# A change to a kernel

A Trainium2 kernel in Tile. Each change is traced through the code before it is run; then its result is given, and at the end why.

## The inputs

From the reference program:

~~~python
D_MODEL = 1024
BATCH = 1
SEQ = 4096
DEPTH = 1
HEAD_DIM = 64
GROUP_W = D_MODEL // 4
HEADS_PER_MIXER = GROUP_W // HEAD_DIM
MIX_W = 4 * GROUP_W
NORM_EPS = 1e-6
GDN_CONV = 4
GDN_CHUNK = 64
SGU_CHUNK = 128
SGU_LN_EPS = 1e-5
SC_CONV = 3
RW_DECAY_LORA = 64
RW_AAA_LORA = 64
RW_GATE_LORA = 128
RW_GN_EPS = 64e-5
RW_IN_W = 3 * GROUP_W + RW_DECAY_LORA + RW_AAA_LORA + RW_GATE_LORA
IN_SIZES = (3 * GROUP_W, GROUP_W, HEADS_PER_MIXER, HEADS_PER_MIXER, GROUP_W, GROUP_W,
            GROUP_W, GROUP_W, GROUP_W, RW_IN_W)
IN_W = sum(IN_SIZES)
N_GROUPS = 8
EXPERTS_PER_GROUP = 8
N_EXPERTS = N_GROUPS * EXPERTS_PER_GROUP
TOP_K = 2
D_EXPERT = 256
MOE_BLOCK = 128
kernel_name = "hybrid_headgroup_gdn_sgu_conv_rwkv7_hmoe"
F32 = jnp.float32
~~~

The reference program's inputs, by name, type and shape:

~~~text
x: float32 [1, 4096, 1024]
c: float32 [1, 1024]
ada_w: float32 [1, 1024, 6144]
ada_b: float32 [1, 6144]
mix_norm_g: float32 [1, 1024]
ffn_norm_g: float32 [1, 1024]
w_in: float32 [1, 1024, 3336]
w_out: float32 [1, 1024, 1024]
gdn_conv_w: float32 [1, 4, 768]
gdn_a_log: float32 [1, 4]
gdn_dt_bias: float32 [1, 4]
gdn_norm_g: float32 [1, 64]
sgu_ln_g: float32 [1, 256]
sgu_ln_b: float32 [1, 256]
sgu_w: float32 [1, 4, 128, 128]
sgu_b: float32 [1, 4, 128]
sc_conv_w: float32 [1, 3, 256]
rw_mu: float32 [1, 1024]
rw_w0: float32 [1, 256]
rw_w_up: float32 [1, 64, 256]
rw_a0: float32 [1, 256]
rw_a_up: float32 [1, 64, 256]
rw_g_up: float32 [1, 128, 256]
rw_k_k: float32 [1, 256]
rw_k_a: float32 [1, 256]
rw_r_k: float32 [1, 4, 64]
rw_gn_g: float32 [1, 256]
rw_gn_b: float32 [1, 256]
moe_w_group: float32 [1, 1024, 8]
moe_b_group: float32 [1, 8]
moe_w_router: float32 [1, 1024, 64]
moe_b_router: float32 [1, 64]
moe_w_gate: float32 [1, 64, 1024, 256]
moe_w_up: float32 [1, 64, 1024, 256]
moe_w_down: float32 [1, 64, 256, 1024]
final_norm_g: float32 [1024]
~~~

## The kernel

This version passes the check below. Parts that the changes do not touch are left out, as marked.

~~~python
import heapq
import math
from contextlib import ExitStack, nullcontext
import concourse.bass as bass
import concourse.tile as tile
from concourse import mybir
F32 = mybir.dt.float32
F32R = mybir.dt.float32r
BF = mybir.dt.bfloat16
I32 = mybir.dt.int32
U32 = mybir.dt.uint32
AF = mybir.ActivationFunctionType
# ... lines 13 to 16 left out
D = 1024
KT = 8
TB = 512
TM = 256
CH = 64
CB = TM // CH
DN = 2 * 2 * CB * 65 * CH
XN = 2 * 2 * CB * 2 * 32 * 32
HALF = [slice(0, 64), slice(64, 128)]
# ... lines 26 to 29 left out
def tp(tc, name, bufs=1, **k):
# ... lines 31 to 33 left out
class Trunk:
# ... lines 35 to 74 left out
    def act(self, out, in_, func, bias=0.0, scale=1.0, accum_out=None):
# ... lines 76 to 79 left out
        if func not in CHEAP and self.act_load is not None:
            ins = getattr(i, "ins", i)
            self.tc.add_manual_dep(ins, self.act_load.name, NOSYNC, reason="table order")
            self.act_cur.append(ins)
        return i
    def consts(self):
        nc, A = self.nc, self.A
        cp = self.cp = self.ctx.enter_context(tp(self.tc, "cp", 1))
        self.dram = self.ctx.enter_context(self.tc.tile_pool(name="dram", bufs=1, space=DRAM))
        def aff(name, shape, fill, keep, tests):
            t = cp.tile(shape, F32, name=name)
            nc.gpsimd.memset(t, keep)
            for pattern, base, cm, op in tests:
                nc.gpsimd.affine_select(t, t, pattern=pattern, compare_op=op, fill=fill, base=base,
                                        channel_multiplier=cm)
            return t
        self.ident = aff("ident", [128, 128], 0.0, 1.0, [([[1, 128]], 0, -1, ALU.is_equal)])
        self.tri2 = cp.tile([128, 128], F32, name="tri2")
        nc.vector.memset(self.tri2, 0.0)
        for s in HALF:
            nc.vector.memset(self.tri2[s, s], 1.0)
        self.sum2 = cp.tile([128, 128], F32R, name="sum2")
        nc.vector.tensor_copy(self.sum2, self.tri2)
        nc.gpsimd.affine_select(self.tri2, self.tri2, pattern=[[1, 128]], compare_op=ALU.is_ge, fill=0.0,
                                base=0, channel_multiplier=-1)
        self.eps = {}
    def parts(self, pool, x, bufs):
        hi, lo = (pool.tile([128, 512], F32R, name="sum" + n, tag="sumh", bufs=bufs) for n in "hl")
        x = x.rearrange("p h t -> p (h t)")
        self.act(hi, x, AF.Copy)
        self.nc.vector.tensor_tensor(lo, x, hi.bitcast(F32), op=ALU.subtract)
        return hi, lo
    def sums(self, ps, x):
        for i in range(2):
            self.nc.tensor.matmul(ps.rearrange("p h t -> p (h t)"), self.sum2, x[i], start=not i, stop=bool(i))
    def const_col(self, v):
        if v not in self.eps:
            t = self.cp.tile([128, 1], F32, name=f"cc{len(self.eps)}")
            self.nc.vector.memset(t, v)
            self.eps[v] = t
        return self.eps[v]
    def col(self, pool, src, n, name):
        t = pool.tile([128, n], F32, name=name)
        self.nc.sync.dma_start(t, src.rearrange("(n p) -> p n", p=128))
        return t
    def row(self, pool, src, n, name):
        t = pool.tile([128, n], F32, name=name)
        self.nc.sync.dma_start(t, bass.AP(tensor=src.tensor, offset=src.offset, ap=[[0, 128], [1, n]]))
        return t
    def rsqrt_small(self, pool, x, eps, scale, tag):
        nc = self.nc
        shape = list(x.shape)
        v = pool.tile(shape, F32, name=tag + "v", tag=tag + "v")
        nc.vector.tensor_scalar(v, x, scale, eps, op0=ALU.mult, op1=ALU.add)
        r = pool.tile(shape, F32, name=tag + "r", tag=tag + "r")
        self.use_set(LNEXP)
        self.act(r, v, AF.Ln)
        self.act(r, r, AF.Exp, scale=-0.5)
        t = pool.tile(shape, F32, name=tag + "t", tag=tag + "t")
        nc.vector.tensor_tensor(t, r, r, op=ALU.mult)
        nc.vector.tensor_tensor(t, t, v, op=ALU.mult)
        nc.vector.tensor_scalar(t, t, -0.5, 1.5, op0=ALU.mult, op1=ALU.add)
        nc.vector.tensor_tensor(r, r, t, op=ALU.mult)
        return r
    def ada_begin(self, pool, psum, ptag):
        nc, A = self.nc, self.A
        self.cact = self.cp.tile([128, KT], F32, name="cact")
        nc.sync.dma_start(self.cact, A["c"].rearrange("o (k p) -> p (o k)", p=128))
        self.use_set(SILU)
        self.act(self.cact, self.cact, AF.Silu)
        self.one_c = self.cp.tile([128, 1], F32, name="one_c")
        nc.vector.memset(self.one_c, 1.0)
        v = pool.tile([128, 128], F32, name="adav", tag="jk")
        nc.sync.dma_start(v[0:2 * KT], A["ada_b"][0, 0:2 * D].rearrange("(n p) -> n p", p=128))
        nc.sync.dma_start(v[2 * KT:3 * KT], A["mix_norm_g"][0].rearrange("(n p) -> n p", p=128))
        ps = psum.tile([128, 512], F32, name="adap", tag=ptag)
        nc.tensor.transpose(ps[:, :3 * KT], v[0:3 * KT], self.ident[0:3 * KT, 0:3 * KT])
        self.adab = pool.tile([128, 3 * KT], F32, name="adab")
        nc.vector.tensor_copy(self.adab, ps[:, :3 * KT])
        self.modd = self.dram.tile([6, D], F32, name="modd")
    def ada_step(self, pool, j, k, hp=None):
        nc, A = self.nc, self.A
        V = nc.vector
        if k == 0:
            self.ada_acc = pool.tile([128, D], F32, name="adaa", tag="adaa", bufs=2)
        m = 512 if hp else D
        for c in range(0, D, m):
            w = hp.tile([128, m], F32R, name="adaw", tag="hsl").bitcast(F32) if hp else pool.tile([128, m], F32, name="adaw", tag="hx", bufs=6)
            nc.sync.dma_start(w, A["ada_w"][0, k * 128:k * 128 + 128, j * D + c:j * D + c + m])
            acc = self.ada_acc[:, c:c + m]
            if k == 0:
# ... lines 171 to 184 stand in the diff
                              row[0:1].rearrange("o (q k) -> o q k", k=KT))
        else:
            nc.sync.dma_start(self.modd[j:j + 1], row[0:1])
    def mod_row(self, pool, j):
        t = pool.tile([128, D], F32, name=f"modr{j}")
        self.nc.sync.dma_start(t, self.modd[j][None, :].to_broadcast([128, D]))
        return t
    def h_setup(self, pool, hp, psum, ptag):
        nc = self.nc
        mod = self.cp.tile([128, 2, KT], F32, name="mod")
        for j in range(2):
            for k in range(KT):
                self.ada_step(pool, j, k, hp)
            ps = psum.tile([128, 512], F32, name="adap", tag=ptag)
            for q in range(KT):
                nc.tensor.matmul(ps[:, q:q + 1], self.ada_acc[:, q * 128:q * 128 + 128], self.one_c, start=True, stop=True)
            nc.vector.tensor_tensor(mod[:, j, :], ps[:, 0:KT], self.adab[:, j * KT:j * KT + KT], op=ALU.add)
        self.hsh, self.hsc = mod[:, 0, :], mod[:, 1, :]
        nc.vector.scalar_tensor_tensor(self.hsc, self.hsc, 1.0, self.adab[:, 2 * KT:], op0=ALU.add, op1=ALU.mult)
        self.hs_hi = self.dram.tile([self.NT, KT, 128, TB], F32, name="hs_hi")
        self.hs_lo = self.dram.tile([self.NT, KT, 128, TB], F32, name="hs_lo")
    def h_rows(self, pool, t):
        nc, A = self.nc, self.A
        x = A["x"][0]
        ss = pool.tile([128, 4], F32, name="hss", tag="hss", bufs=2)
        xs = []
        for q in range(4):
            xt = pool.tile([128, D], F32, name="hx", tag="hx", bufs=6)
            r0 = t * TB + q * 128
            nc.sync.dma_start(xt, x[r0:r0 + 128, :])
            jk = pool.tile([128, D], BF, name="hjk", tag="jk")
            self.act(jk, xt, AF.Square, accum_out=ss[:, q:q + 1])
            xs.append(xt)
        return xs, ss
    def h_norm(self, pool, xs, ss):
        r = self.rsqrt_small(pool, ss, 1e-6, 1.0 / D, "hr")
        for q in range(4):
            self.nc.vector.tensor_scalar(xs[q], xs[q], r[:, q:q + 1], None, op0=ALU.mult)
    def h_make(self, pool, hp, psum, ptag, t, xs, h):
        nc = self.nc
        for k in range(KT):
            ps = psum.tile([128, 512], F32, name="hps", tag=ptag)
            for q in range(4):
                nc.tensor.transpose(ps[:, q * 128:(q + 1) * 128], xs[q][:, k * 128:(k + 1) * 128], self.ident)
            f = pool.tile([128, TB], F32, name="hf", tag="hf", bufs=2)
            self.act(f, ps, AF.Identity, bias=self.hsh[:, k:k + 1], scale=self.hsc[:, k:k + 1])
            hi = hp.tile([128, TB], F32R, name="hhi", tag="hsl")
            nc.vector.tensor_copy(hi, f)
            lo = hp.tile([128, TB], F32R, name="hlo", tag="hsl")
            nc.vector.tensor_tensor(lo, f, hi.bitcast(F32), op=ALU.subtract)
            nc.gpsimd.dma_start(self.hs_hi[t, k], hi.bitcast(F32))
            self.h_ins = nc.gpsimd.dma_start(self.hs_lo[t, k], lo.bitcast(F32)).ins
            h[0].append(hi)
            h[1].append(lo)
            yield
    def h_load(self, hp, t, go=lambda f: f()):
        n = TB // TM
        s = slice((t % n) * TM, (t % n) * TM + TM)
        xs = [hp.tile([128, KT, TM], F32R, name=nm, tag=nm) for nm in ("hhi", "hlo")]
        for k in range(0, KT, 2):
            for x, src in zip(xs, (self.hs_hi, self.hs_lo)):
                go(lambda x=x, src=src, k=k: self.nc.sync.dma_start(
                    x[:, k:k + 2, :].bitcast(F32), src[t // n, k:k + 2, :, s].rearrange("k p t -> p k t")))
        return [[x[:, k, :] for k in range(KT)] for x in xs]
    def h_next(self, hp, t, gen):
        loads = []
        if t + 1 < len(self.seq) and t + 1 != self.S // TM:
            self.hl.append(self.h_load(hp, self.seq[t + 1], loads.append))
        for i, x in enumerate(gen):
            if i >= 9 and i % 2 and loads:
                loads.pop(0)()
            yield x
        for f in loads:
            f()
    def fill_load(self, i, names, wp, hp, raw):
        yield from self.conv_load(names, wp, raw)
        if self.seq[self.S // TM:]:
            self.hl.append(self.h_load(hp, self.conv_at[i]))
        yield
    def h_raw(self, hp):
# ... lines 265 to 270 left out
    def w_tiles(self, pool, n, name):
        w = []
        for g in range((n + 255) // 256):
            m = min(n - 256 * g, 256)
            w.append([pool.tile([128, KT, m], F32R, name=f"{name}{g}{x}") for x in ("h", "l")])
# ... lines 276 to 314 left out
    def inv_setup(self, pool):
# ... lines 316 to 319 left out
        for i in range(2):
# ... lines 321 to 323 left out
            self.xds.append(xd)
# ... lines 325 to 331 left out
        for i in range(2):
            self.xb.append(pool.tile([128, 2 * CB, CH], F32, name=f"xb{i}"))
# ... lines 334 to 346 left out
        with self.tc.high_priority(offset=PRI):
# ... lines 348 to 416 left out
    def rwkv_setup(self, wp, hp, pool):
# ... lines 418 to 426 left out
        self.w0 = self.row(pool, A["rw_w0"][0], 256, "w0")
# ... lines 428 to 446 left out
        for n in ("rw_gn_g", "rw_gn_b"):
# ... lines 448 to 450 left out
            self.gn.append(x)
# ... lines 452 to 460 left out
        for i in range(2):
            dp = pool.tile([128, 2, CB, CH + 1], F32, name=f"rdp{i}")
            nc.vector.memset(dp[:, :, :, 0:1], 1.0)
            self.rdp.append(dp)
# ... lines 465 to 473 left out
        self.act(dst, ps, AF.Copy, scale=self.omu[:, c:c + 1])
# ... lines 475 to 511 left out
        ps = P()
# ... lines 513 to 523 left out
        ps = P()
# ... lines 525 to 552 left out
        ps = P()
        self.sums(ps, parts)
        rs = T("rrs")
        self.act(rs, ps, AF.Ln, bias=self.const_col(1e-12))
# ... lines 557 to 563 left out
        ps = P()
# ... lines 565 to 571 left out
        self.act(di, ps, AF.Exp, scale=-1.0)
# ... lines 573 to 587 left out
        ps = P()
# ... lines 589 to 595 left out
    def rwkv_gram(self, pool, psum, t):
# ... lines 597 to 602 left out
        for c in range(CB):
            pgs = [psum.tile([128, 2, 2, CH], F32, name="pg", tag="pg") for _ in HALF]
            for hp in range(2):
                for pg, rows in zip(pgs, HALF):
                    nc.tensor.matmul(pg[:, hp].rearrange("p a t -> p (a t)"),
                                     st["L"][rows, hp, c].rearrange("p a t -> p (a t)"),
                                     st["R"][rows, hp, c].rearrange("p a t -> p (a t)"), start=True, stop=True)
            for par in range(2):
                nc.vector.tensor_tensor(g4[c][:, :, par], pgs[par],
                                        self.gmask[:, None].to_broadcast([128, 2, 2, CH]), op=ALU.mult)
                rows = HALF[par]
                nc.vector.tensor_copy(N[rows, c], g4[c][rows, :, par, 0, :])
# ... lines 615 to 617 left out
        for c in range(CB):
            dc = st["dc"][:, :, c - 1] if c else self.sts[t - 1]["dc"][:, :, CB - 1] if t else None
            for par in range(2):
                rows = HALF[par]
                a = g4[c][rows, :, par, 0, :]
                if dc is None:
                    nc.gpsimd.tensor_copy(a, R[rows, :, c, 0, :])
                else:
                    nc.gpsimd.tensor_tensor(a, R[rows, :, c, 0, :], dc[rows, :, None].to_broadcast([64, 2, CH]), op=ALU.mult)
# ... lines 627 to 670 left out
            py = psum.tile([128, 2, 64], F32, name="py", tag="py")
# ... lines 672 to 740 left out
        ps = psum.tile([128, CB, 2, CH], F32, name="pbig", tag="inv")
# ... lines 742 to 748 left out
        ps = psum.tile([128, 2, TM], F32, name="pbig", tag="inv")
# ... lines 750 to 779 left out
    def first_setup(self, wp, pool, rawp, psum, ptag):
        nc, A = self.nc, self.A
        self.mix_setup(pool, 6, 2)
        self.lng = self.row(pool, A["sgu_ln_g"][0], 256, "lng")
        self.lnb = self.row(pool, A["sgu_ln_b"][0], 256, "lnb")
# ... lines 785 to 794 left out
        ps = psum.tile([128, 4, 128], F32, name="wsp", tag=ptag)
# ... lines 796 to 803 left out
        self.alog = self.row(self.cp, A["gdn_a_log"][0], 4, "alog")
        self.dtb = self.row(self.cp, A["gdn_dt_bias"][0], 4, "dtb")
        self.gab = self.cp.tile([128, self.S // 128, 8], F32, name="gab")
    def first_tile(self, pool, psum, t, h, norm, make):
# ... lines 808 to 817 left out
        for s in range(4):
# ... lines 819 to 831 left out
            vf.append(g)
        us = []
        for hp in range(2):
# ... lines 835 to 838 left out
            us.append(u)
        r = self.rsqrt_small(pool, mv[:, :, 1], 1e-5, 1.0, "fr")
        norm()
# ... lines 842 to 846 left out
        for c in range(2):
            ps = P()
            for _ in self.project_g(ps, self.f_x, h, c * 128):
                if c and not has_conv:
                    next(make, 0), next(make, 0)
            d = T(f"fx{c}", 1)
            self.rwkv_shift(d, ps, c)
            xx.append(d)
# ... lines 855 to 868 left out
        if has_conv:
            lora()
            P1 = lambda: P()[:, None, :]
            for hp in range(2):
                n = 0
                for _ in self.short_conv(T, P1, self.f_c, h, slice(hp, hp + 1), tk):
                    n += 1
                    if hp and n > 8:
                        next(make, 0), next(make, 0)
        for _ in make:
# ... lines 879 to 893 left out
    def short_conv(self, T, P, w, h, hs, tk):
# ... lines 895 to 897 left out
        shape = (128, nh, n)
        def project(g):
            ps = P()
            for i in range(nh):
                yield from self.project_g(ps[:, i], w, h, 256 * g + (hs.start + i) * 128)
                if i < nh - 1:
                    yield
            return ps
        ps = yield from project(2)
        hx = T("fhx", 1, shape)
        self.act(hx, ps, AF.Copy)
        yield
        ps = yield from project(1)
        y = T("fy", 1, shape)
        V.tensor_tensor(y, ps, hx, op=ALU.mult)
        o = T("fco", 2, shape)
        for i in range(nh):
            wc = lambda j: self.scw[:, hs.start + i, j:j + 1]
            yc = self.yc[:, hs.start + i]
            self.act(o[:, i], y[:, i], AF.Copy, scale=wc(2))
            for j in range(2):
                d = 2 - j
                V.scalar_tensor_tensor(o[:, i, d:n], y[:, i, 0:n - d], wc(j), o[:, i, d:n], op0=ALU.mult, op1=ALU.add)
                V.scalar_tensor_tensor(o[:, i, 0:d], yc[:, j:2], wc(j), o[:, i, 0:d], op0=ALU.mult, op1=ALU.add)
            V.tensor_copy(yc, y[:, i, n - 2:n])
        yield
        ps = yield from project(0)
        V.tensor_tensor(o, o, ps, op=ALU.mult)
        nc.gpsimd.dma_start(self.oT[4 + hs.start:4 + hs.stop, :, tk].rearrange("h p t -> p h t"), o)
        yield
    def conv_load(self, names, pool, raw):
        w = [None] * 3
        for g, nm in zip((2, 1, 0), names):
            w[g] = [pool.tile([128, KT, 256], F32R, name=nm + x) for x in "hl"]
            self.w_load(w[g], raw, 2048, self.A["w_in"][0], 1544 + 256 * g)
            yield
        self.cvw = w
    def fill(self, i, P, wp, hp, T, psum):
        n, m = self.S // TM, self.conv_at[i + 1] - self.conv_at[i]
        self.seq = list(range(n)) + list(range(self.conv_at[i], self.conv_at[i + 1]))
        if not m:
            return []
        names = [("gd", "rw")[i] + x for x in "102"]
        raw = self.h_raw(hp)
        parts = [(lambda: self.fill_load(i, names, wp, hp, raw), [n + x for x in P["load"]])]
        for t in range(m):
            a, b = (n + P["at"][t + j] for j in range(2))
            parts.append((lambda t=t: self.h_next(hp, n + t, self.conv_fill(i, T, psum, t)), spread(a, b, 24)))
        return parts
    def conv_fill(self, i, T, psum, t):
        P = lambda: psum.tile([128, 2, TM], F32, name="pbig", tag="big")
        s = self.conv_at[i] + t
        yield from self.short_conv(T, P, self.cvw, self.hl[self.S // TM + t], slice(0, 2), slice(s * TM, s * TM + TM))
    def first(self):
        tc, A = self.tc, self.A
        with ExitStack() as c:
            pool_ = lambda n, b=1, **k: Pool(c.enter_context(tp(tc, n, b, **k)), n, b)
            wp, hp, pool, hw = pool_("f_w"), pool_("f_h", 18), pool_("f"), pool_("f_hw")
            psum = BufPsum(pool_("f_ps", space=PSUM), {"big": 6, "ada": 2})
            raw = lambda: hw.tile([128, D], F32, name="wraw", tag="hx", bufs=6)
            self.ada_begin(hw, psum, "ada")
            xs, ss = self.h_rows(hw, 0)
            self.h_norm(hw, xs, ss)
            self.f_sv = [wp.tile([128, KT, 264], F32R, name=f"sv{x}") for x in ("h", "l")]
            self.f_su, self.f_x, self.f_c = (self.w_tiles(wp, n, nm) for n, nm in ((256, "su"), (256, "lx"), (768, "cv")))
            w = A["w_in"][0]
            self.h_setup(hw, hp, psum, "ada")
            raw2 = lambda: hp.tile([128, TB], F32R, name="wraw2", tag="hsl").bitcast(F32)
            self.w_load(self.f_sv, raw2, TB, w, 1288)
            self.w_load(self.f_sv, raw2, TB, w, 1024, 8, 256)
            h = [], []
            for _ in self.h_make(hw, hp, psum, "big", 0, xs, h):
                pass
            room = [("fu", 2), ("fco", 2), ("fu", 2), ("fco", 2), ("fx0", 1), ("fx1", 1), ("fy", 1), ("fhx", 1)]
            def raw3():
                n, b = room.pop(0)
                return pool.tile([128, TB], F32, name="wraw3", tag=n, bufs=b)
            self.w_load(self.f_su[0], raw3, TB, w, 1032)
            self.w_load(self.f_x[0], raw3, TB, w, 3080)
            self.first_setup(wp, pool, raw, psum, "ada")
# ... lines 978 to 983 stand in the diff
                    if t + 1 < self.NT:
# ... lines 985 to 996 stand in the diff
    def gdn_scalars(self, pool, psum):
        nc, A = self.nc, self.A
        V = nc.vector
        NT = self.S // 128
        alog, dtb = self.alog, self.dtb
        room = []
        for g, b in (("go", 2), ("go", 2), ("gsq2", 1), ("gE", 2)):
            x = pool.tile([128, 4, 128], F32, name="gscr", tag=g, bufs=b)
            room += [x[:, i] for i in range(4)]
        T = lambda n: room.pop()[:, :NT * 4].rearrange("p (n h) -> p n h", h=4)
        b4 = lambda r: r[:, None, :].to_broadcast([128, NT, 4])
        x, e, w1, m, l = T("gx"), T("ge"), T("gw1"), T("gm"), T("gl")
        V.tensor_tensor(x, self.gab[:, :, 0:4], b4(dtb), op=ALU.add)
        self.act(e, x, AF.Abs)
        self.use_set(LNEXP)
        self.act(e, e, AF.Exp, scale=-1.0)
        V.tensor_scalar(w1, e, 1.0, None, op0=ALU.add)
        V.tensor_scalar(m, w1, 1.0, None, op0=ALU.is_equal)
        self.act(l, w1, AF.Ln)
        V.scalar_tensor_tensor(w1, w1, -1.0, m, op0=ALU.add, op1=ALU.add)
        V.reciprocal(w1, w1)
        V.tensor_tensor(l, l, w1, op=ALU.mult)
        V.tensor_tensor(l, l, m, op=ALU.add)
        V.tensor_tensor(l, l, e, op=ALU.mult)
        V.scalar_tensor_tensor(x, x, 0.0, l, op0=ALU.max, op1=ALU.add)
        self.act(alog, alog, AF.Exp)
        V.scalar_tensor_tensor(x, x, -1.0, b4(alog), op0=ALU.mult, op1=ALU.mult)
        bet = T("gbet")
        self.use_set(SIG)
        self.act(bet, self.gab[:, :, 4:8], AF.Sigmoid)
        ps = psum.tile([128, 512], F32, name="gps", tag="pg")
        nc.tensor.matmul(ps[:, :NT * 4], self.tri2, x.rearrange("p n h -> p (n h)"), start=True, stop=True)
        gc = T("ggc")
        V.tensor_copy(gc.rearrange("p n h -> p (n h)"), ps[:, :NT * 4])
        R = NT * 4
        rows = []
        for src in (gc, bet):
            ps = psum.tile([128, 512], F32, name="gps", tag="pg")
            nc.tensor.transpose(ps[:R, :128], src.rearrange("p n h -> p (n h)"), self.ident)
            r = room.pop().rearrange("p (c t) -> p c t", c=2)
            V.tensor_copy(r[:R].rearrange("p c t -> p (c t)"), ps[:R, :128])
            rows.append(r)
        tl = room.pop().rearrange("p (c t) -> p c t", c=2)
        V.tensor_tensor(tl[:R], rows[0][:R, :, 63:64].to_broadcast([R, 2, 64]), rows[0][:R], op=ALU.subtract)
        self.use_set(LNEXP)
        self.act(tl[:R], tl[:R], AF.Exp)
        ps = psum.tile([128, 512], F32, name="gps", tag="pg")
        nc.tensor.transpose(ps[:, :R], tl[:R].rearrange("p c t -> p (c t)"), self.ident[:R, :R])
        tlc = pool.tile([128, NT, 2, 2], F32, name="gtl")
        V.scalar_tensor_tensor(tlc.rearrange("p n h q -> p (n h q)"), ps[:, :R], -1.0, bet.rearrange("p n h -> p (n h)"),
                               op0=ALU.mult, op1=ALU.mult)
        self.tl_col = tlc
        self.gcd = None
        cols = []
        for i, r in enumerate(rows):
            d = self.dram.tile([NT, 4, 128], F32, name=f"grd{i}")
            nc.sync.dma_start(d.rearrange("n h t -> (n h) t"), r[:R].rearrange("p c t -> p (c t)"))
            if i == 0:
                self.gcd = d
            q = room.pop().rearrange("p (c t) -> p c t", c=2)
            for hp in range(2):
                for c2 in range(2):
                    o = (hp * 2 + c2) * NT
                    nc.sync.dma_start(q[o:o + NT],
                                      d[:, 2 * hp:2 * hp + 2, c2 * 64:c2 * 64 + 64])
            ps = psum.tile([128, 512], F32, name="gps", tag="pg")
            nc.tensor.transpose(ps[:, :R], q[:R].rearrange("p a t -> p (a t)"), self.ident[:R, :R])
            cc = pool.tile([128, NT, 2, 2], F32, name=f"gcol{i}")
            V.tensor_copy(cc.rearrange("p n c h -> p h c n"), ps[:, :R].rearrange("p (h c n) -> p h c n", h=2, c=2))
            cols.append(cc.rearrange("p n c h -> p (n c) h"))
        self.gc_col, self.nbe_col = cols
        V.tensor_scalar(self.nbe_col, self.nbe_col, -1.0, None, op0=ALU.mult)
    def gdn_setup(self, wp, hp, pool, psum):
        nc, A = self.nc, self.A
        raw = self.h_raw(hp)
        self.g_w = self.w_tiles(wp, 1024, "gd")
        for g in (1, 0, 2, 3):
            self.w_load(self.g_w[g], raw, 2048, A["w_in"][0], 256 * g)
        self.hl = [self.h_load(hp, 0)]
        self.aux = self.dram.tile([self.S // TM, 128, 2, TM], F32, name="gd_z")
# ... lines 1077 to 1091 left out
    def gdn_prep(self, pool, psum, t):
# ... lines 1093 to 1132 left out
        for x in (k, q):
# ... lines 1134 to 1136 left out
            sqs.append(self.parts(pool, sq, 4))
# ... lines 1138 to 1162 left out
        ps = P()
# ... lines 1164 to 1268 left out
        ps = psum.tile([128, 2, TM], F32, name="pbig", tag="inv")
# ... lines 1270 to 1272 left out
        V.scalar_tensor_tensor(z, ps, self.ng, z, op0=ALU.mult, op1=ALU.mult)
# ... lines 1274 to 1294 left out
    def out_room(self, pool):
        nc, S = self.nc, self.S
        self.h2d = self.dram.tile([S, D], F32, name="h2d")
        self.acc = self.dram.tile([S + 128, D], F32, name="acc")
        z = pool.tile([128, 256], F32, name="zrow")
        nc.vector.memset(z, 0.0)
        for x in (self.acc,):
            nc.gpsimd.dma_start(x[S:S + 128, :].rearrange("p (a b) -> p a b", b=256),
                                z[:, None, :].to_broadcast([128, D // 256, 256]))
# ... lines 1304 to 1312 left out
    def out_setup(self, wp, rawp, pool, psum):
        nc, A = self.nc, self.A
        S = self.S
        self.o_w = [[wp.tile([128, KT, 512], F32R, name=f"wo{g}{x}") for x in ("h", "l")] for g in range(2)]
        raw = lambda: rawp.tile([128, D], F32, name="wraw", tag="ox", bufs=6)
        for g in range(2):
            for o in (0, 256):
                self.w_load(self.o_w[g], raw, D, A["w_out"][0], 512 * g + o, 256, o)
        self.gtm, self.shf, self.scf = (self.mod_row(pool, j) for j in (2, 3, 4))
        g = self.row(pool, A["ffn_norm_g"][0], D, "ffng")
# ... lines 1323 to 1363 left out
    def route(self, pool, psum, b, lg):
# ... lines 1365 to 1396 left out
        for k, i in enumerate((i1, i2)):
# ... lines 1398 to 1401 left out
            ohs.append(o)
# ... lines 1403 to 1405 left out
        ps = psum.tile([128, 512], F32, name="rkp", tag="rk")
# ... lines 1407 to 1418 left out
        for k, i in enumerate((i1, i2)):
# ... lines 1420 to 1426 left out
            for q in range(M):
# ... lines 1428 to 1433 left out
                self.lst_ins.append(ins)
    def out_load(self, pool, t, ks):
        nc = self.nc
        for k in ks:
# ... lines 1438 to 1443 left out
            self.om.setdefault(t, []).append((hi, lo))
    def out_dense(self, pool, psum, n):
# ... lines 1446 to 1454 left out
        x = pool.tile([128, D], F32, name="ox", tag="ox", bufs=6)
# ... lines 1456 to 1471 left out
        nc.gpsimd.dma_start(self.acc[r0:r0 + 128, :], x)
        ss = pool.tile([128, 1], F32, name="oss", tag="oss", bufs=2)
        jk = pool.tile([128, D], BF, name="ojk", tag="ojk")
        self.act(jk, x, AF.Square, accum_out=ss)
        r = self.rsqrt_small(pool, ss, 1e-6, 1.0 / D, "or")
        y = pool.tile([128, D], F32, name="oy", tag="oy", bufs=3)
# ... lines 1478 to 1519 left out
    def moe_raw(self, rp, e):
# ... lines 1521 to 1523 left out
        if e < 64:
            for h in range(2):
                for n in ("moe_w_gate", "moe_w_up"):
                    g.append(room())
                    nc.sync.dma_start(g[-1].rearrange("p (k n) -> p k n", k=4),
                                      A[n][0, e].rearrange("(p k) n -> p k n", p=128)[:, 4 * h:4 * h + 4, :])
        if e > 0:
            for f in range(2):
                d.append(room())
# ... lines 1533 to 1559 left out
    def moe_g(self, psum, w, x, tag="mgu", mid=None):
# ... lines 1561 to 1563 left out
        ps = psum.tile([128, 512], F32, name="mgu", tag=tag)
        for k in range(KT):
            if mid is not None and k == KT // 2:
                mid()
# ... lines 1568 to 1584 left out
    def moe_d(self, pool, psum, w, h, tg, tag, bufs):
# ... lines 1586 to 1588 left out
        y = pool.tile([128, D], F32, name="my", tag=tag, bufs=bufs)
# ... lines 1590 to 1598 left out
        nc.gpsimd.indirect_dma_start(out=self.acc, out_offset=bass.IndirectOffsetOnAxis(ap=tg[:, 0:1], axis=0),
# ... lines 1600 to 1626 left out
    def moe(self):
        nc, tc, S = self.nc, self.tc, self.S
        V = nc.vector
        with ExitStack() as c:
# ... lines 1631 to 1637 left out
            more = [pool.tile([128, D], F32, name=f"mxg{i}") for i in range(3)]
# ... lines 1639 to 1648 left out
            def split_d(e, f):
                if f == 0:
                    wd[e] = self.moe_w(wp, "md", 2, D)
                self.moe_split_d(wd[e], raws[e + 1][1][f], f)
            def fetch_x(e):
                if e < 64:
                    xgs[e] = pool.tile([128, D], F32, name="mxg", tag="mxg", bufs=2)
# ... lines 1656 to 1668 left out
            with tc.manual_schedule(engines=ENGINES):
# ... lines 1670 to 1680 left out
                for e in range(64):
# ... lines 1682 to 1689 left out
                    ps = self.moe_g(psum, wg[e], x, mid=lambda: h.append(turn(pend)) if pend else None)
# ... lines 1691 to 1701 left out
                    with tc.If(n > 128, label=f"e{e}"):
# ... lines 1703 to 1709 left out
                        with tc.If(n > 256, label=f"f{e}"):
# ... lines 1711 to 1716 left out
                            with tc.If(n > 384):
# ... lines 1718 to 1722 left out
                                with tc.If(n > 512):
                                    with tc.For_i(512, n, 128) as i:
                                        ix = pool.tile([128, 2], I32, name="mix", tag="mix")
                                        nc.sync.dma_start(ix, self.lst[bass.ds(i + e * S, 128), :])
                                        xg = pool.tile([128, D], F32, name="mxr", tag="mv")
# ... lines 1728 to 1739 left out
    def final(self):
        nc, tc = self.nc, self.tc
        with tp(tc, "fin", 1) as pool:
            fg = self.row(pool, self.A["final_norm_g"], D, "fing")
            for t in range(self.NT):
                ss = pool.tile([128, 4], F32, name="nss", tag="nss", bufs=2)
                xs = []
                for q in range(4):
                    r0 = t * TB + q * 128
                    x = pool.tile([128, D], F32, name="nx", tag="nx", bufs=32)
                    nc.sync.dma_start(x, self.acc[r0:r0 + 128, :])
                    jk = pool.tile([128, D], BF, name="njk", tag="njk", bufs=2)
                    self.act(jk, x, AF.Square, accum_out=ss[:, q:q + 1])
                    xs.append(x)
                r = self.rsqrt_small(pool, ss, 1e-6, 1.0 / D, "nr")
# ... lines 1755 to 1772 left out
        self.pool, self.bufs = pool, bufs
    def tile(self, shape, dt, name, tag):
        return self.pool.tile(shape, dt, name=name, tag=tag, bufs=self.bufs.get(tag, 1))
class Pool:
    def __init__(self, pool, name, bufs):
        self.pool, self.name, self.bufs = pool, name, bufs
    def tile(self, shape, dt, name, tag=None, bufs=None):
        tag = tag or name
        kw = {"bufs": bufs} if bufs else {}
        return self.pool.tile(shape, dt, name=name, tag=tag, **kw)
# ... lines 1783 to 1793 left out
def kernel(**inputs):
# ... lines 1795 to 1801 left out
    for name in _INS:
        a = _np.ascontiguousarray(inputs[name])
        arrays[f"in_{name}_dram"] = a
        args.append(nc.dram_tensor(f"in_{name}_dram", a.shape, _mybir.dt.from_np(a.dtype), kind="ExternalInput").ap())
    for i, (shape, dtype) in enumerate(_OUTS):
        dt = _mybir.dt.from_np(_np.dtype(dtype))
        args.append(nc.dram_tensor(f"out_{i}_dram", shape, dt, kind="ExternalOutput").ap())
# ... lines 1809 to 1813 left out
~~~

## The check

Each version is built for the chip and then run in the instruction-level simulator with its race detector on. The run must end, and the outputs must be finite and agree with the reference within bounds. A version can fail by a data race, a semaphore race, a deadlock, NaN or inf, wrong values, a read of memory that it has not written, or a refusal by the build. The simulator fills memory that was never written with NaN and refuses most reads of bytes that still belong to an earlier tile. Tile gives a tile its slot at its first write; tiles of one tag take their slots in the order in which the code first writes them, while other ready work may be reordered; a deadlock over slots is found when the kernel is built.

## Change 1, to the kernel above

~~~diff
--- before.py
+++ after.py
@@ -171,14 +171,14 @@
                 V.tensor_scalar(acc, w, self.cact[:, 0:1], None, op0=ALU.mult)
             else:
                 V.scalar_tensor_tensor(acc, w, self.cact[:, k:k + 1], acc, op0=ALU.mult, op1=ALU.add)
-    def ada_row(self, pool, psum, j, ptag):
+    def ada_row(self, pool, psum, j, ptag, acc):
         nc, A = self.nc, self.A
         row = pool.tile([128, D], F32, name="adar", tag="adaa", bufs=2)
         nc.sync.dma_start(row[0:1], A["ada_b"][0:1, j * D:j * D + D])
         for n in range(2):
             s = slice(n * 512, n * 512 + 512)
             ps = psum.tile([128, 512], F32, name="adap", tag=ptag)
-            nc.tensor.matmul(ps[0:1], self.one_c, self.ada_acc[:, s], start=True, stop=True)
+            nc.tensor.matmul(ps[0:1], self.one_c, acc[:, s], start=True, stop=True)
             nc.vector.tensor_tensor(row[0:1, s], row[0:1, s], ps[0:1], op=ALU.add)
         if j == 3:
             nc.sync.dma_start(self.modd[j:j + 1].rearrange("o (k q) -> o q k", k=KT),
@@ -978,6 +978,7 @@
             for g in (2, 1, 0):
                 self.w_load(self.f_c[g], raw, D, w, 1544 + 256 * g)
             n = -(-4 * KT // (self.NT - 1))
+            todo = []
             with tc.manual_schedule(engines=PE):
                 for t in range(self.NT):
                     norm, make, h1 = (lambda: None), iter(()), ([], [])
@@ -985,12 +986,14 @@
                         xs, ss = self.h_rows(hw, t + 1)
                         norm = lambda xs=xs, ss=ss: self.h_norm(hw, xs, ss)
                         make = self.h_make(hw, hp, psum, "big", t + 1, xs, h1)
+                    rows, todo = todo, []
                     for i in range(n * t, min(n * t + n, 4 * KT)):
                         j, k = 2 + i // KT, i % KT
                         self.ada_step(hw, j, k)
                         if k == KT - 1:
-                            self.ada_row(hw, psum, j, "ada")
-                    self.first_tile(pool, psum, t, h, norm, make)
+                            todo.append((j, self.ada_acc))
+                    mid = lambda norm=norm, rows=rows: (norm(), [self.ada_row(hw, psum, j, "ada", x) for j, x in rows])
+                    self.first_tile(pool, psum, t, h, mid, make)
                     if t == 1:
                         self.out_room(hw)
                     h = h1
~~~

### Trace

1. Hunks, in order.
 - `ada_row` gains a parameter `acc`; its matmul reads `acc[:, s]` instead of `self.ada_acc[:, s]`. It touches pool tag `"adaa"` (bufs=2) and PSUM tag `"ada"` (2 bufs).
 - `todo = []` is created before the tile loop.
 - `ada_row` is no longer called at `k == KT - 1`. The pair `(j, self.ada_acc)` goes to `todo`, `rows` takes the previous trip's list, and the lambda `mid` (norm, then the `ada_row` calls) is passed to `first_tile` in place of `norm`.

2. Names and closures. `mid` binds `norm` and `rows` as defaults, so each trip keeps its own. `ada_row(self, pool, psum, j, ptag, acc)` is called as `(hw, psum, j, "ada", x)`, which matches. The stored `self.ada_acc` is the tile object itself; a later `k == 0` rebinds the attribute without changing the stored one. The right accumulator is read.

3. Loop numbers. S = 4096 and TB = 512 give NT = 8, so n = ceil(32/7) = 5.
 - t=0: i 0..4, j=2, k 0..4.
 - t=1: i 5..7 finish j=2, todo=[2]; i 8, 9 start j=3.
 - t=2: rows=[2]; i 10..14, j=3, k 2..6.
 - t=3: rows=[]; i=15 finishes j=3, todo=[3]; i 16..19, j=4, k 0..3.
 - t=4: rows=[3]; i 20..23 finish j=4, todo=[4]; i=24 starts j=5, k=0.
 - t=5: rows=[4]; i 25..29, j=5, k 1..5.
 - t=6: i 30, 31 finish j=5, todo=[5].
 - t=7: rows=[5]; no steps left.
 Every row is emitted, since j=5 is stored at t=6 and run at t=7. The last trip loses nothing.

4. Slots of `"adaa"`. Both `self.ada_acc = pool.tile([128, D], F32, name="adaa", tag="adaa", bufs=2)` and `row = pool.tile([128, D], F32, name="adar", tag="adaa", bufs=2)` draw on two slots. Before the change the first-write order was acc2, row2, acc3, row3, and so on, never more than two live. Now the order is acc2, acc3, row2, acc4, acc5, row3, row4, row5.

5. t=2: can row2 get a slot with acc2 and acc3 live? Its first write is `nc.sync.dma_start(row[0:1], A["ada_b"]...)`. acc2's last readers are the two matmuls of the same `ada_row`. They read `self.one_c` and `acc` and write `ps`; none needs row2. Two `"ada"` buffers exist, one per half. Both matmuls can run ahead of the row load, acc2 is freed, row2 takes its slot, and the adds follow. This trip passes only because both PSUM buffers are available.

6. t=3: acc4 needs a slot while acc3 and row2 hold both. row2 is freed after its store to `self.modd`, which waits on nothing later. acc4 takes that slot.

7. t=4: acc3 and acc4 hold both slots. `ada_step` with i=24 first-writes acc5 by `V.tensor_scalar(acc, w, self.cact[:, 0:1], ...)`, earlier in code than `mid`. acc5 must wait for acc3, freed by row 3's two matmuls, which can fill both `"ada"` buffers. acc5 then takes acc3's slot. Next in tag order is row3, but acc4 and acc5 are now both live.

8. Who frees a slot for row3? acc4's readers are the matmuls of `ada_row(4)` at t=5; acc5's are those of `ada_row(5)` at t=7. `ada_row(4)` needs an `"ada"` PSUM buffer for its `ps`. Both are held by row 3's halves until `nc.vector.tensor_tensor(row[0:1, s], row[0:1, s], ps[0:1], op=ALU.add)` reads them, and that add needs row3 loaded. The cycle is: row3's load, acc4's release, row 4's matmul, a free `ps`, row 3's add, row3's load. acc5 is reached only through later `ada` matmuls and offers no exit.

9. Could reordering put row3 ahead of acc5? First writes of one tag keep code order, and acc5 precedes row3. Ready work elsewhere cannot free acc4, because its reader lacks a PSUM buffer. Hidden `"ada"` users in `first_tile`, if any, could only take buffers away.

10. Remaining place: the `j == 3` store to `self.modd` and the later `mod_row` reads keep their tracked dependencies; they are merely later. Matmul operands are unchanged in shape and dtype.

11. Weighing: values and names are sound, but the two-slot tag has acc4 and acc5 live while row3 is needed, and the two PSUM buffers close the cycle. No schedule that respects tag order escapes it. A slot deadlock at build is forecast.

Verdict before the run: it deadlocks (chance of passing: 4 in 100).

### Result

The version deadlocked.

~~~text
DeadlockException: Deadlock detected!
Tile adar_3097 (needed by I-3098, InstDMACopy from kernel.py::177) is waiting for a slot of tag 'adaa' of pool 'f_hw' (bufs=2); all of that tag's slots are held by adaa_2422, adaa_2888.
Tile hx_3799 (needed by I-3800, InstDMACopy from kernel.py::214) is waiting for a slot of tag 'hx' (without tag= or offset=, a tile's tag is its name) of pool 'f_hw' (bufs=6); all of that tag's slots are held by hx_3326, hx_3330, hx_3334, hx_3338, hx_3791, hx_3795.
Tile adap_3564 (needed by I-3565, InstMatmult from kernel.py::181) is waiting for a slot of tag 'ada' of pool 'f_ps' (bufs=2); all of that tag's slots are held by adap_3099, adap_3102.
If the tiles on a line above must be live at the same time, raise bufs= for their tag or give some of them another tag.
  line 1812, in kernel: with _tile.TileContext(nc) as tc:
~~~

## Trying a fix

Step 8 found it: adar_3097 is row3's load at line 177, adaa_2422 and adaa_2888 are acc4 and acc5, adap_3099 and adap_3102 are row3's halves, and adap_3564 is row4's. The row needs a slot outside "adaa"; "hx" has equal-sized ones.

~~~diff
--- before.py
+++ after.py
@@ -174,5 +174,5 @@
     def ada_row(self, pool, psum, j, ptag, acc):
         nc, A = self.nc, self.A
-        row = pool.tile([128, D], F32, name="adar", tag="adaa", bufs=2)
+        row = pool.tile([128, D], F32, name="adar", tag="hx", bufs=6)
         nc.sync.dma_start(row[0:1], A["ada_b"][0:1, j * D:j * D + D])
         for n in range(2):
~~~

Only accumulators now share "adaa": acc4 follows acc2, and acc5 follows acc3, whose two matmuls fit the two "ada" buffers. In "hx", four xs tiles leave two slots; the weight tile waiting with acc5 takes one and row3 the other, so its adds free PSUM. The shape matches existing "hx" tiles, so no space is added. The remaining risk is a slot wait through left-out lines of first_tile. Chance of passing: 90 in 100.

The patched version passed the check.

The run confirms that moving `row` to `"hx"` ends the slot cycle, and that no left-out line of `first_tile` brings another deadlock; it was not run on a chip. The patch cures the fault for the check and keeps the deferral whole. In exchange, each row now takes one of the six `"hx"` slots that the `xs` and weight tiles rotate through. No other printed place needs the same mend.

## Why change 1 failed

The rule, from the message and the check's text: a tile gets a slot at its first write, and one tag's tiles are first written in code order. The slots of a tag must therefore not all be held by tiles whose last readers wait, directly or through other buffers, on the tile that asks for one. In the kernel before change 1 `ada_row` ran at `k == KT - 1`, before the next accumulator's first write, so at most one accumulator was live when the row asked for its slot.

On a chip. The build stops while the instructions are being ordered, so no program exists and nothing reaches a chip.

The trace in hindsight. Steps 7 and 8 decided it, and both hold: the message names the holders that step 8 derived.

Step 9's remark on hidden `"ada"` users rested on left-out lines. The message settles it: both buffers are held by row 3's own halves. The trace did not foresee the `hx_3799` wait, which is likely downstream: four of its holders are t=5's `h_rows` tiles, whose transposes come after the stuck matmul in code order. The patched version passed, so the deferral hid no second fault that the check can see.

To carry over. When a consumer is deferred past the next producer and both draw slots from one tag, list that tag's first writes in the new code order and check, for each, that the last readers of at least one holder can run without it, counting the PSUM buffers those readers need.
